# A change to a kernel

A Trainium2 kernel in Tile. Each change is traced through the code before it is run; then its result is given, and at the end why.

## The inputs

From the reference program:

~~~python
D_MODEL = 1024
BATCH = 1
SEQ = 512
DEPTH = 1
D_MIX = D_MODEL
GDN_HEADS = 4
GDN_HEAD_DIM = 128
GDN_WIDTH = GDN_HEADS * GDN_HEAD_DIM
CONV_WIDTH = 5
CHUNK = 64
SWA_HEADS = 8
SWA_HEAD_DIM = 64
SWA_WIDTH = SWA_HEADS * SWA_HEAD_DIM
DILATION_PATTERNS = ((128, 1), (512, 4), (2048, 16))
BAND_BLOCK = 64
REL_BUCKETS = 32
REL_MAX_DISTANCE = 1024
D_FF = 2816
EPS = 1e-6
NEG_BIG = -1e30
SPLITS = (3 * GDN_WIDTH, GDN_WIDTH, 2 * GDN_HEADS, 2 * GDN_HEADS, 3 * SWA_WIDTH)
N_IN = sum(SPLITS)
kernel_name = "hybrid_gdn_dilated_swa_macaron"
_drawn_inputs = setup_inputs
def setup_inputs(seed: int = 0) -> dict:
    key = jax.random.key(seed)
    ks = jax.random.split(key, 24)
    f32 = jnp.float32
    def dense(k, shape, fan_in):
        return jax.random.normal(k, shape, f32) * (fan_in ** -0.5)
    def gain(k, shape):
        return 1.0 + 0.02 * jax.random.normal(k, shape, f32)
    x = jax.random.normal(ks[0], (BATCH, SEQ, D_MODEL), f32)
    ffn1_norm = gain(ks[1], (DEPTH, D_MODEL))
    ffn1_w_gate = dense(ks[2], (DEPTH, D_MODEL, D_FF), D_MODEL)
    ffn1_w_up = dense(ks[3], (DEPTH, D_MODEL, D_FF), D_MODEL)
    ffn1_w_down = dense(ks[4], (DEPTH, D_FF, D_MODEL), D_FF)
    mix_norm = gain(ks[5], (DEPTH, D_MODEL))
    w_in = dense(ks[6], (DEPTH, D_MODEL, N_IN), D_MODEL)
    conv_w = dense(ks[7], (DEPTH, 3 * GDN_WIDTH, CONV_WIDTH), CONV_WIDTH)
    a_log = jnp.log(jax.random.uniform(ks[8], (DEPTH, 2, GDN_HEADS), f32, 1.0, 16.0))
    dt = jnp.exp(jax.random.uniform(ks[9], (DEPTH, 2, GDN_HEADS), f32, math.log(1e-3), math.log(1e-1)))
    dt_bias = dt + jnp.log(-jnp.expm1(-dt))
    gdn_norm_w = gain(ks[10], (DEPTH, GDN_HEAD_DIM))
    q_norm_w = gain(ks[11], (DEPTH, SWA_HEAD_DIM))
    k_norm_w = gain(ks[12], (DEPTH, SWA_HEAD_DIM))
    rel_bias = 0.2 * jax.random.normal(ks[13], (REL_BUCKETS, SWA_HEADS), f32)
    w_out = dense(ks[14], (DEPTH, D_MIX, D_MODEL), D_MIX)
    ffn2_norm = gain(ks[15], (DEPTH, D_MODEL))
    ffn2_w_gate = dense(ks[16], (DEPTH, D_MODEL, D_FF), D_MODEL)
    ffn2_w_up = dense(ks[17], (DEPTH, D_MODEL, D_FF), D_MODEL)
    ffn2_w_down = dense(ks[18], (DEPTH, D_FF, D_MODEL), D_FF)
    final_norm = gain(ks[19], (DEPTH, D_MODEL))
    return {"x": x, "ffn1_norm": ffn1_norm, "ffn1_w_gate": ffn1_w_gate, "ffn1_w_up": ffn1_w_up,
            "ffn1_w_down": ffn1_w_down, "mix_norm": mix_norm, "w_in": w_in, "conv_w": conv_w,
            "a_log": a_log, "dt_bias": dt_bias, "gdn_norm_w": gdn_norm_w, "q_norm_w": q_norm_w,
            "k_norm_w": k_norm_w, "rel_bias": rel_bias, "w_out": w_out, "ffn2_norm": ffn2_norm,
            "ffn2_w_gate": ffn2_w_gate, "ffn2_w_up": ffn2_w_up, "ffn2_w_down": ffn2_w_down,
            "final_norm": final_norm}
def setup_inputs(seed=0):
    import zlib
    import numpy as np
    out = dict(_drawn_inputs(seed))
    spreads = {}
    factors = {'ffn1_norm': 5.608,
     'mix_norm': 4.291,
     'gdn_norm_w': 6.895,
     'q_norm_w': 8.0,
     'k_norm_w': 8.0,
     'rel_bias': 11.54,
     'ffn2_norm': 7.77,
     'final_norm': 8.043}
    for name, (base, spread) in spreads.items():
        noise = np.random.default_rng([zlib.crc32(name.encode()), seed]).standard_normal(out[name].shape)
        drawn = base * np.exp(spread * noise) if base else spread * noise
        out[name] = jnp.asarray(drawn.astype(out[name].dtype))
    for name, factor in factors.items():
        out[name] = (out[name] * factor).astype(out[name].dtype)
    return out
~~~

## The kernel

This version passes the check below. Parts that the changes do not touch are left out, as marked.

~~~python
import math
from contextlib import ExitStack
import numpy as np
import concourse.bass as bass
import concourse.tile as tile
from concourse import mybir
from concourse._compat import with_exitstack
F32 = mybir.dt.float32
F32R = mybir.dt.float32r
AF = mybir.ActivationFunctionType
ALU = mybir.AluOpType
AX = mybir.AxisListType
P = 128
T = 512
NKT = 8
NF = 22
NH = 4
NC = 4
SB = 32
EPS = 1e-6
NEG = -1e30
C_F1, C_MIX, C_F2, C_FIN = 0, 8, 16, 24
C_CONV = 32
C_GDN, C_QN, C_KN = 92, 93, 94
C_ALOG, C_DT = 95, 103
# ... lines 26 to 32 stand in the diff
    def _call(self, f, *a, **k):
        if self.fixed and self.last is not None:
            with self.tc.issue_after(self.last.ins):
                self.last = f(*a, **k)
        else:
            self.last = f(*a, **k)
        return self.last
    def matmul(self, *a, **k):
        return self._call(self.te.matmul, *a, **k)
    def transpose(self, *a, **k):
        return self._call(self.te.transpose, *a, **k)
def interleave(streams):
    due = {i: 0.0 for i in range(len(streams))}
    need, events, t = {}, {}, 0.0
    while due:
# ... lines 48 to 56 left out
        y = next(streams[i], None)
        if y is None:
            del due[i]
        elif y[0] == "set":
            events[y[1]] = t + y[2]
        elif y[0] == "need":
# ... lines 63 to 67 left out
def encoder_layer(ctx, tc, xT, gu1, dn1, win, wab, wo1, wo2, gu2, dn2, cols, relb, masks, onehot, lnc, sel, out):
    nc = tc.nc
    te, ve, se, gp, sy = PEQueue(tc, nc.tensor), nc.vector, nc.scalar, nc.gpsimd, nc.sync
    const = ctx.enter_context(tc.tile_pool(name="const", bufs=1))
    xp_ = ctx.enter_context(tc.tile_pool(name="xp", bufs=1))
    wp = ctx.enter_context(tc.tile_pool(name="wp", bufs=2))
    WF = {"pool": None}
    tp = ctx.enter_context(tc.tile_pool(name="tp", bufs=2))
    ps = ctx.enter_context(tc.tile_pool(name="ps", bufs=2, space=bass.MemoryType.PSUM))
    dr = ctx.enter_context(tc.tile_pool(name="dr", bufs=1, space=bass.MemoryType.DRAM))
    def pmm(name):
        return ps.tile([P, T], F32, tag="mm", name=name, bufs=2)
# ... lines 80 to 97 stand in the diff
        return xp_.tile([P, T], dt, tag=tag, name=name or tag)
    x = [slot(f"x{k}") for k in range(NKT)]
    xh, xl = [None] * NKT, [None] * NKT
    R = const.tile([P, T], F32, name="R")
    col = const.tile([P, N_COLS], F32, name="col")
    wqk = const.tile([P, 2], F32, name="wqk")
    mk = const.tile([P, N_MASK], F32, name="mk")
    ones = const.tile([P, P], F32, name="ones")
    eps = const.tile([P, 1], F32, name="eps")
    sy.dma_start(out=x[0], in_=xT[0])
    gp.dma_start(out=col, in_=cols)
    gp.memset(ones, 1.0)
    gp.memset(eps, EPS)
    ve.tensor_scalar(out=wqk[:, 0:1], in0=col[:, C_QN:C_QN + 1], scalar1=-0.0625, scalar2=None, op0=ALU.mult)
    ve.tensor_scalar(out=wqk[:, 1:2], in0=col[:, C_KN:C_KN + 1], scalar1=-0.5, scalar2=None, op0=ALU.mult)
    LE = "natural_log_exp_and_others"
    act = {"silu": [], "pre": None, "nm": 0}
    def silu(o, i):
        act["silu"].append(se.activation(o, i, AF.Silu))
    def preload():
        with ExitStack() as es:
            for i in act["silu"][-8:]:
                es.enter_context(tc.issue_after(i.ins))
            act["pre"] = se.preload_act_table_set(LE)
        act["silu"] = []
    def lx(*a, **k):
        with tc.issue_after(act["pre"].ins):
            return se.activation(*a, **k)
    cnt = [0]
    def wload(src, n, k, big=False, parts=1, then=None):
# ... lines 128 to 132 left out
        raw = pool.tile([P, sz], F32, tag=tg + "raw", name="wraw", bufs=br)
        hi = pool.tile([P, sz], F32R, tag=tg + "hi", name="whi", bufs=bs)
        lo = pool.tile([P, sz], F32R, tag=tg + "lo", name="wlo", bufs=bs)
        sv = src.rearrange("p a b -> p (a b)")
        cnt[0] += 1
        eng = ve if big and (cnt[0] % 2 or cnt[0] == 2) else gp
        for i in range(parts):
            s = slice(i * w // parts, (i + 1) * w // parts)
# ... lines 141 to 148 left out
            se.copy(hi[:, s], raw[:, s])
# ... lines 150 to 155 left out
        ve.tensor_tensor(out=o, in0=a, in1=b.bitcast(F32), op=ALU.subtract)
    def split(hi, lo, src):
        se.copy(hi, src)
        sub(lo, src, hi)
    def mm3(o, wh, wl, rh, rl, start, stop):
        te.matmul(o, lhsT=wh, rhs=rh, start=start, stop=False)
        te.matmul(o, lhsT=wh, rhs=rl, start=False, stop=False)
        act["mm"] = te.matmul(o, lhsT=wl, rhs=rh, start=False, stop=stop)
    def rsq(o, src, n, tag="sq"):
# ... lines 165 to 167 left out
        lx(o, src, AF.Ln, bias=eps, scale=1.0 / n)
        lx(o, o, AF.Exp, scale=-0.5)
        se.activation(a, o, AF.Square, scale=1.0 / math.sqrt(n))
        ve.scalar_tensor_tensor(out=a, in0=src, scalar=n * EPS, in1=a, op0=ALU.add, op1=ALU.mult)
        ve.scalar_tensor_tensor(out=o, in0=a, scalar=-3.0, in1=o, op0=ALU.add, op1=ALU.mult)
    class Norm:
        def __init__(self, ccol):
            self.acc = tmp("ssq", "ssq", bufs=1)
            self.c = ccol
        def add(self, k, do_split=True):
            self.sq(k)
            if do_split:
                self.split(k)
        def sq(self, k):
            if k == 0:
                se.activation(self.acc, x[0], AF.Square)
            else:
                sq = tmp("sq", "sq")
                se.activation(sq, x[k], AF.Square)
                gp.tensor_tensor(out=self.acc, in0=self.acc, in1=sq, op=ALU.add)
        def split(self, k):
            w = col[:, self.c + k:self.c + k + 1]
            xh[k], xl[k] = slot(f"xh{k}", dt=F32R), slot(f"xl{k}", dt=F32R)
            self.last = se.mul(xh[k], x[k], w)
# ... lines 192 to 198 stand in the diff
            ve.tensor_scalar(out=R, in0=R, scalar1=-0.5, scalar2=None, op0=ALU.mult)
    def ffn(gu, dn, norm, nxt, then=None, late=False):
        with tc.tile_pool(name="wf", bufs=2, reuse_waits="tile") as wf, \
                tc.tile_pool(name="hp", bufs=1, reuse_waits="tile") as hp:
            WF["pool"] = wf
            hh = [hp.tile([P, T], F32R, name=f"hh{f}") for f in range(NF)]
            hl = [hp.tile([P, T], F32R, name=f"hl{f}") for f in range(NF)]
            for f in range(NF):
                pg, pu = palt("pg"), palt("pu")
                for j, pt in ((0, pg), (1, pu)):
                    if f == 0 and late:
                        for u in (0, 4):
                            wh, wl = wload(gu[f, j, :, u:u + 4], 4, P)
                            for k in range(u, u + 4):
                                mm3(pt, wh[:, k - u], wl[:, k - u], xh[k], xl[k], k == 0, k == NKT - 1)
                        continue
                    first = then if f == 0 and j == 0 else None
                    wh, wl = wload(gu[f, j], NKT, P, True, 2 if first else 1, first)
                    for k in range(NKT):
                        mm3(pt, wh[:, k], wl[:, k], xh[k], xl[k], k == 0, k == NKT - 1)
                if f == 0:
                    if then is not None or late:
                        with tc.issue_after(norm.last.ins):
                            for k in range(NKT):
                                norm.sq(k)
# ... lines 224 to 230 left out
            for d in range(NKT):
                pd = palt("pd")
                for f0, n in ((0, 8), (8, 8), (16, 6)):
                    wh, wl = wload(dn[d, :, f0:f0 + n], n, P, True)
                    for i in range(n):
                        f = f0 + i
                        mm3(pd, wh[:, i], wl[:, i], hh[f], hl[f], f == 0, f == NF - 1)
                ve.scalar_tensor_tensor(out=x[d], in0=pd, scalar=0.5, in1=x[d], op0=ALU.mult, op1=ALU.add)
# ... lines 239 to 245 left out
    ident = mk[:, M_ID:M_ID + P]
# ... lines 247 to 255 left out
    with ExitStack() as mctx:
        mp = mctx.enter_context(tc.tile_pool(name="mp", bufs=1, reuse_waits="tile"))
        def mt(shape, name, tag=None, dt=F32, bufs=1):
            return mp.tile(shape, dt, name=name, tag=tag or name, bufs=bufs)
# ... lines 260 to 267 left out
        def run(g):
            for _ in g:
                pass
        te.fixed = True
        def bias():
            rb = mt([32, 8], "rb")
            gp.dma_start(out=rb, in_=relb)
            for i in range(2):
# ... lines 276 to 280 left out
                pv = pat("pv")
# ... lines 282 to 295 left out
        qT = mt([P, NH, T], "qT")
        kT = mt([P, NH, T], "kT")
        ktok = mt([P, NH, NC, P], "ktok")
        vtok = mt([P, NH, NC, P], "vtok")
        M = [mt([P, NH * NC, P], f"M{d}") for d in range(2)]
        def conv(j, dst):
            pt = pmm("pc")
            yield from proj(pt, j)
# ... lines 304 to 306 left out
            ve.tensor_tensor(out=xp[:, 2:T + 2], in0=pt, in1=R, op=ALU.mult)
            cw = C_CONV + j * 5
            se.mul(dst, xp[:, 0:T], col[:, cw:cw + 1])
            for t in range(1, 5):
                ve.scalar_tensor_tensor(out=dst, in0=xp[:, t:t + T], scalar=col[:, cw + t:cw + t + 1], in1=dst,
                                        op0=ALU.mult, op1=ALU.add)
        def to_tok(srcT, dst):
            pt = pat("ptr")
            for c in range(NC):
                te.transpose(out=pt[:, c * P:(c + 1) * P], in_=srcT[:, c * P:(c + 1) * P], identity=ident)
            se.copy(dst.rearrange("p c d -> p (c d)"), pt)
        sm = mctx.enter_context(tc.tile_pool(name="sm", bufs=1, reuse_waits="tile"))
        def smt(n):
            return sm.tile([P, 32], F32, name=n)
        def v8(t):
            return t.rearrange("p (c h) -> p c h", c=NC)
        def dhc(t):
            return t.rearrange("p (d h c) -> p d h c", d=2, h=NH)
        vb = {}
        def proj_v(pr):
            pt = pfl("pvb")
            yield from proj(pt, 24 + pr)
            u = tmp("g", "vbT")
            ve.tensor_tensor(out=u, in0=pt, in1=R, op=ALU.mult)
            yield 0.0, 1.5
            ptv = pat("ptv")
            for c in range(NC):
                te.transpose(out=ptv[:, c * P:(c + 1) * P], in_=u[:, c * P:(c + 1) * P], identity=ident)
            for hh in range(2):
                t = slot(f"x{2 * pr + hh}", "vb", F32R).rearrange("p (j e) -> p j e", j=4)
                src = ptv.rearrange("p (j e) -> p j e", j=4)[:, :, hh * 64:(hh + 1) * 64]
                se.copy(t[:, :, 0:64], src)
                sub(t[:, :, 64:128], src, t[:, :, 0:64])
                vb[2 * pr + hh] = t
            yield 0.43, 0.0
        k0 = conv(4, kT[:, 0])
        for _ in range(4):
            next(k0)
        n2.rstd()
        run(k0)
        run(conv(0, qT[:, 0]))
        v0 = proj_v(0)
        for _ in range(4):
# ... lines 350 to 356 stand in the diff
        ve.tensor_copy(abT, pabT[:, 0:64])
        abv = abT.rearrange("p (c s h) -> p c s h", c=NC, s=2)
        av, bv = abv[:, :, 0, :], abv[:, :, 1, :]
        gt = mt([P, T], "gt", tag="ql")
        a_t, ax, y, s_, s2, acc, bx, by = (gt[:, 32 * i:32 * i + 32] for i in range(8))
        g0 = s2
        beta = smt("beta")
        ea = sm.tile([P, 8], F32, name="ea")
        lx(ea, col[:, C_ALOG:C_ALOG + 8], AF.Exp)
        ve.tensor_tensor(out=v8(a_t), in0=av, in1=col[:, C_DT:C_DT + 8].unsqueeze(1).broadcast_to([P, NC, 8]), op=ALU.add)
        ve.scalar_tensor_tensor(out=ax, in0=a_t, scalar=-1.0, in1=a_t, op0=ALU.mult, op1=ALU.max)
        lx(y, ax, AF.Exp, scale=-1.0)
        ve.tensor_scalar(out=s_, in0=y, scalar1=2.0, scalar2=None, op0=ALU.add)
        ve.reciprocal(s_, s_)
        ve.tensor_tensor(out=s_, in0=s_, in1=y, op=ALU.mult)
        ve.tensor_tensor(out=s2, in0=s_, in1=s_, op=ALU.mult)
        ve.tensor_scalar(out=acc, in0=s2, scalar1=2.0 / 19.0, scalar2=2.0 / 17.0, op0=ALU.mult, op1=ALU.add)
        for n in (15, 13, 11, 9, 7, 5, 3, 1):
            ve.tensor_tensor(out=acc, in0=acc, in1=s2, op=ALU.mult)
            ve.tensor_scalar(out=acc, in0=acc, scalar1=2.0 / n, scalar2=None, op0=ALU.add)
        ve.tensor_tensor(out=acc, in0=acc, in1=s_, op=ALU.mult)
        ve.scalar_tensor_tensor(out=acc, in0=a_t, scalar=0.0, in1=acc, op0=ALU.max, op1=ALU.add)
        ve.scalar_tensor_tensor(out=v8(g0), in0=v8(acc), scalar=-1.0,
                                in1=ea.unsqueeze(1).broadcast_to([P, NC, 8]), op0=ALU.mult, op1=ALU.mult)
        ve.scalar_tensor_tensor(out=v8(bx), in0=bv, scalar=-1.0, in1=bv, op0=ALU.mult, op1=ALU.max)
        lx(by, bx, AF.Exp, scale=-1.0)
        ve.tensor_scalar(out=v8(bx), in0=bv, scalar1=0.0, scalar2=None, op0=ALU.min)
        lx(bx, bx, AF.Exp)
        ve.tensor_scalar(out=by, in0=by, scalar1=1.0, scalar2=None, op0=ALU.add)
        ve.reciprocal(by, by)
        ve.tensor_tensor(out=bx, in0=bx, in1=by, op=ALU.mult)
        g = smt("g")
        for d in range(2):
            for src, dst in ((g0, g), (bx, beta)):
                ve.tensor_copy(dhc(dst)[:, d], v8(src)[:, :, d * NH:(d + 1) * NH].rearrange("p c h -> p h c"))
        run(conv(5, kT[:, 1]))
        run(v0)
        bias()
# ... lines 395 to 401 stand in the diff
                          start=True, stop=True)
        cs = sm.tile([P, 96], F32, name="cs")
        act["dexp"] = lx(cs, pcs[:, 0:96], AF.Exp)
        neg_eg, c1, bdec = smt("neg_eg"), smt("c1"), smt("bdec")
        ve.tensor_scalar(out=neg_eg, in0=cs[:, 0:32], scalar1=-1.0, scalar2=None, op0=ALU.mult)
        def sc(t, d, h, c, base=0):
            i = base + d * 16 + h * 4 + c
            return t[:, i:i + 1]
        def decay(h):
            for d in range(2):
                gb = mt([P, T], "gb", tag="L", bufs=3)
                for c in range(NC):
                    if d:
                        se.mul(gb[:, c * P:(c + 1) * P], INC[d], sc(g, d, h, c))
# ... lines 416 to 422 stand in the diff
            with tc.issue_after(act["dexp"].ins):
                silu(t, t)
        zs_d = dr.tile([NH, P, T], F32, name="zs_d")
        def proj_z(h):
            pt = pfl("pz")
            yield from proj(pt, 12 + h)
            z = tmp("g", "z")
            ve.tensor_tensor(out=z, in0=pt, in1=R, op=ALU.mult)
            silu1(z)
            sy.dma_start(out=zs_d[h], in_=z)
        int_d = dr.tile([NC, P, 8, P], F32, name="int_d")
        D1 = dr.tile([2, 16, 4, SB * SB], F32, name="D1")
        ZA = dr.tile([2, 16, 4, SB * SB], F32, name="ZA")
        ZB = dr.tile([2, 16, 4, SB * SB], F32, name="ZB")
        wk = sm.tile([P, 16], F32, name="wk")
        wq = sm.tile([P, 16], F32, name="wq")
        n2k = sm.tile([P, 16], F32, name="n2k")
        def gram_in(h):
            sqs = []
            for t in (kT, qT):
                silu1(t[:, h])
                sq = tmp("sq", "sq2")
                se.activation(sq, t[:, h], AF.Square)
                sqs.append(sq)
# ... lines 447 to 463 stand in the diff
            for c in range(NC):
                s = slice(c * P, (c + 1) * P)
                te.matmul(pkq[:, s], lhsT=kT[:, h, s], rhs=qT[:, h, s], start=True, stop=True)
            for d in range(2):
                decv = M[d][:, h * NC:(h + 1) * NC, :]
                itr = tmp("u", "itr").rearrange("p (c i) -> p c i", c=NC)
                itv = itr if d == 0 else itr[:, ::-1, :]
                ve.tensor_tensor(out=itv, in0=pkq.rearrange("p (c i) -> p c i", c=NC),
                                 in1=INC[d].unsqueeze(1).broadcast_to([P, NC, P]), op=ALU.mult)
                gp.tensor_tensor(out=itv, in0=itv, in1=decv, op=ALU.mult)
                sy.dma_start(out=int_d[:, :, d * NH + h, :].rearrange("s p i -> p s i"), in_=itr)
                for c in range(NC):
                    ve.scalar_tensor_tensor(out=decv[:, c, :], in0=pkk[:, c * P:(c + 1) * P],
                                            scalar=sc(c1, d, h, c), in1=decv[:, c, :], op0=ALU.mult, op1=ALU.mult)
        decay(0)
        decay(1)
        run(conv(6, kT[:, 2]))
        decay(2)
        decay(3)
        sqs = gram_in(0)
        run(conv(2, qT[:, 2]))
        gram(0, sqs)
        sqs = gram_in(1)
        run(conv(7, kT[:, 3]))
        gram(1, sqs)
        sqs = gram_in(2)
        run(conv(3, qT[:, 3]))
        gram(2, sqs)
        v1 = proj_v(1)
        for _ in range(4):
            next(v1)
        sqs = gram_in(3)
        gram(3, sqs)
        run(v1)
        for d in range(2):
            for b in range(4):
                s = slice(b * SB, (b + 1) * SB)
                sy.dma_start(out=D1[d, :, b, :].rearrange("m (r c) -> r m c", r=SB), in_=M[d][s, :, s])
        for d in range(2):
            for p2 in range(2):
                l0, h0 = p2 * 64, p2 * 64 + SB
                r0, c0 = (h0, l0) if d == 0 else (l0, h0)
                gp.memset(M[d][r0:r0 + SB, :, c0:c0 + SB], 0.0)
            r0, c0 = (64, 0) if d == 0 else (0, 64)
            gp.memset(M[d][r0:r0 + 64, :, c0:c0 + 64], 0.0)
        ivn, hlf, t16 = sm.tile([P, 16], F32, name="ivn"), sm.tile([P, 16], F32, name="hlf"), sm.tile([P, 16], F32, name="t16")
        gp.memset(hlf, 0.5)
        gp.tensor_tensor(out=ivn, in0=wk, in1=hlf, op=ALU.pow)
        ve.reciprocal(t16, ivn)
        ve.tensor_tensor(out=t16, in0=t16, in1=wk, op=ALU.mult)
        ve.tensor_tensor(out=ivn, in0=ivn, in1=t16, op=ALU.add)
        pend = {}
        def proj_pair_qk(pr):
            ts = pend[pr] = []
            for isq in (True, False):
                pt = pmm("pqk")
# ... lines 520 to 522 left out
                sq = tmp("sq", "sq4")
                se.activation(sq, t, AF.Square)
                ts.append((isq, t, sq))
        def proj_pair_n(pr):
# ... lines 527 to 529 left out
            for isq, t, sq in ts:
# ... lines 531 to 534 left out
                rs = tmp("g", "rsb")
                rsq(rs, pn, 64.0)
                n = mt([P, T], "qn" if isq else "kn")
                ve.scalar_tensor_tensor(out=n[:, ::-1] if isq else n, in0=t,
                                        scalar=wqk[:, 0:1] if isq else wqk[:, 1:2], in1=rs, op0=ALU.mult, op1=ALU.mult)
                qkn[isq] = n
            yield ("set", f"norm{pr}", 6.0)
        qkn = {}
        def split_pair():
            qn, kn = qkn[True], qkn[False]
            QA = [mt([P, T], f"QA{i}", dt=F32R) for i in range(2)]
            KA = [mt([P, T], f"KA{i}", dt=F32R) for i in range(2)]
            ql = mt([P, T], "ql", dt=F32R)
            for i in range(2):
                me = slice(64 * i, 64 * i + 64)
                ot = slice(64 - 64 * i, 128 - 64 * i)
                se.copy(QA[i][me, :], qn[me, :])
                se.copy(KA[i][me, :], kn[me, :])
                ve.tensor_copy(QA[i][ot, :], qn[me, :])
                sub(KA[i][ot, :], kn[me, :], KA[i][me, :])
                sub(ql[me, :], qn[me, :], QA[i][me, :])
            return {True: QA, False: KA, "ql": ql}
        MM = mt([P, 2, SB, SB], "MM", tag="S2")
        ZZ = mt([P, 2, SB, SB], "ZZ", tag="S3")
        Mb, Mt, Zs, ZsT = MM[:, 0], MM[:, 1], ZZ[:, 0], ZZ[:, 1]
        stp = tmp("ssq", "stp", bufs=1)
# ... lines 561 to 564 left out
        gp.memset(Zs.rearrange("p r c -> p (r c)")[:, 0:SB * SB:SB + 1], 1.0)
        for s in range(SB - 1):
            nr, ncol = s + 1, SB - 1 - s
            ts = []
            for e in range(min(2, nr)):
                ne = (nr - e + 1) // 2
                t = stp[:, 256 * e:256 * e + ne * ncol].rearrange("p (r c) -> p r c", c=ncol)
                rs_ = slice(e, nr, 2)
                ve.tensor_tensor(out=t, in0=Zs[:, rs_, s:s + 1].broadcast_to([P, ne, ncol]),
                                 in1=Mt[:, s:s + 1, s + 1:SB].broadcast_to([P, ne, ncol]), op=ALU.mult)
                ts.append((rs_, t))
            for rs_, t in ts:
                ve.tensor_tensor(out=Zs[:, rs_, s + 1:SB], in0=Zs[:, rs_, s + 1:SB], in1=t, op=ALU.subtract)
# ... lines 578 to 580 left out
        ZTt = mt([P, 2, 16, 64], "ZT", tag="S4")
        ZT = [ZTt[:, d] for d in range(2)]
        for d in range(2):
            Zd, ZTd = (ZA, ZB) if d == 0 else (ZB, ZA)
            z0, z1 = ((0, SB), (SB, 64)) if d == 0 else ((SB, 64), (0, SB))
            for p2 in range(2):
                gp.memset(ZT[d][p2 * 64 + z0[0]:p2 * 64 + z0[1], :, z1[0]:z1[1]], 0.0)
            for b in range(4):
                s = slice(b * SB, (b + 1) * SB)
# ... lines 590 to 654 stand in the diff
            def vtr():
                h, vT = tr.pop(0)
                pt = pat("ptr")
                for c in range(NC):
                    te.transpose(out=pt[:, c * P:(c + 1) * P], in_=vT[:, c * P:(c + 1) * P], identity=ident)
                for c in range(NC):
                    ve.tensor_scalar(out=vtok[:, h, c, :], in0=pt[:, c * P:(c + 1) * P],
                                     scalar1=ivn[:, h * 4 + c:h * 4 + c + 1], scalar2=0.5, op0=ALU.mult, op1=ALU.mult)
                return 0.43, 0.0
            for h in range(NH):
                vT = mt([P, T], "vT", tag="L", bufs=3)
                yield from conv(8 + h, vT)
                silu1(vT)
                tr.append((h, vT))
# ... lines 669 to 677 left out
            yield ("set", "vtok", 2.0)
            yield from proj_pair_n(0)
            yield from proj_v(2)
            for pr in range(1, 4):
                yield from proj_pair_qk(pr)
                yield from proj_pair_n(pr)
                if pr == 1:
                    yield from proj_v(3)
# ... lines 686 to 692 stand in the diff
            its, rs, vds, vns = {}, {}, {}, {}
            order = sorted((10 * s + 5 * d + 2 * stage, s, d, stage) for s in range(NC) for d in range(2)
                           for stage in range(5))
            for _, s, d, stage in order:
                c = s if d == 0 else NC - 1 - s
                cc = slice(c * P, (c + 1) * P)
                if s % 2 == 0 and (d, stage) == (s // 2, 0):
                    it_ = mt([P, 2, 8, P], "int", tag="S2")
                    for i in range(2):
                        sy.dma_start(out=it_[:, i], in_=int_d[s + i])
                        its[s + i] = it_[:, i]
# ... lines 704 to 749 stand in the diff
        oh_, ol_ = [None] * 8, [None] * 8
        def o_post():
            ve.tensor_scalar(out=wq, in0=wq, scalar1=128.0 * EPS, scalar2=None, op0=ALU.mult)
            ve.scalar_tensor_tensor(out=ss_o, in0=ss_o, scalar=1.0 / 128.0, in1=wq, op0=ALU.mult, op1=ALU.add)
            lx(rs_o, ss_o, AF.Ln)
            lx(rs_o, rs_o, AF.Exp, scale=-0.5)
            ve.tensor_tensor(out=t16, in0=rs_o, in1=rs_o, op=ALU.mult)
            ve.tensor_tensor(out=t16, in0=t16, in1=ss_o, op=ALU.mult)
            ve.scalar_tensor_tensor(out=rs_o, in0=t16, scalar=-3.0, in1=rs_o, op0=ALU.add, op1=ALU.mult)
            zr = mt([P, NH, T], "zr", tag="M0")
            gp.dma_start(out=zr, in_=zs_d.rearrange("h p t -> p h t"))
            goh = mt([P, NH, T], "goh", tag="ktok", dt=F32R)
            gol = mt([P, NH, T], "gol", tag="vtok", dt=F32R)
            for h in range(NH):
                for c in range(NC):
                    i = h * 4 + c
                    o = otok[:, h, c, :]
# ... lines 767 to 775 stand in the diff
                yield 0.43, 3.0
            yield ("set", "opost", 3.0)
        mx = mt([P, 64], "mx")
        den = mt([P, 32], "den")
        rd_d = dr.tile([8, T], F32, name="rd_d")
        obs = []
        def fin(pr):
            oh_[4 + pr], ol_[4 + pr] = slot(f"xh{pr}", "oh", F32R), slot(f"xl{pr}", "ol", F32R)
            split(oh_[4 + pr], ol_[4 + pr], obs[pr])
        def att():
            S, PTs, ous = {}, {}, {}
            def score(n):
                pr, hh, it = n // 8, (n // 4) % 2, n % 4
                h, qk = 2 * pr + hh, S["qk"]
                me = slice(64 * hh, 64 * hh + 64)
                ts_ = slice(it * P, (it + 1) * P)
                if it == 0:
                    S["bw"] = mt([P, 896], "bw", bufs=2)
                    vsrc = vec_d[h:h + 1, :]
                    gp.dma_start(out=S["bw"], in_=bass.AP(tensor=vsrc.tensor, offset=vsrc.offset, ap=[[1, P], [1, 896]]))
                pS = pfl("pS")
                te.matmul(pS, lhsT=qk[True][hh][:, ts_], rhs=qk[False][hh], start=True, stop=False)
                te.matmul(pS, lhsT=qk["ql"][me, ts_], rhs=qk[False][hh][me, :], start=False, stop=True)
                L = S[n] = mt([P, T], "L", bufs=3)
                ve.tensor_tensor_reduce(out=L, in0=pS, in1=S["bw"][:, 128 * it:128 * it + T], op0=ALU.add, op1=ALU.max,
                                        scale=1.0, scalar=NEG, accum_out=mx[:, n:n + 1])
                ve.tensor_scalar(out=mx[:, 32 + n:33 + n], in0=mx[:, n:n + 1], scalar1=-1.0, scalar2=None, op0=ALU.mult)
                lx(L, L, AF.Exp, bias=mx[:, 32 + n:33 + n], accum_out=den[:, n:n + 1])
            def flip(n):
                half = (n // 2) % 2
                if n % 2 == 0:
                    PTs[n // 2] = mt([P, 2, 4, 256], "PT", tag="PT" if half == 0 else "S3", dt=F32R)
                PTh, PTl = PTs[n // 2][:, 0], PTs[n // 2][:, 1]
                L = S.pop(n)
                pT = pat("pT")
                for jt in range(4):
                    te.transpose(out=pT[:, jt * P:(jt + 1) * P], in_=L[:, jt * P:(jt + 1) * P], identity=ident)
                pTv = pT.rearrange("p (j i) -> p j i", j=4)
                d_ = slice((n % 2) * P, (n % 2 + 1) * P)
                se.copy(PTh[:, :, d_], pTv)
                sub(PTl[:, :, d_], pTv, PTh[:, :, d_])
            def mix(n2):
                h, half = n2 // 2, n2 % 2
                pr, hh = h // 2, h % 2
                me = slice(64 * hh, 64 * hh + 64)
                if n2 % 4 == 0:
                    ous[pr] = tmp("xp", "ou", T + 4)[:, 0:T]
# ... lines 823 to 836 stand in the diff
                pdt = pat("pdt")
                te.transpose(out=pdt[0:8, 0:P], in_=dsl, identity=ident)
                dT = tmp("sq", "dT")[0:8, 0:P]
                ve.tensor_copy(dT, pdt[0:8, 0:P])
                gp.dma_start(out=rd_d[2 * pr:2 * pr + 2, :].rearrange("h (i t) -> (h i) t", i=4), in_=dT)
                rdb = tmp("u", "rdb")
                for hh in range(2):
                    rs_ = rd_d[2 * pr + hh:2 * pr + hh + 1, :]
                    gp.dma_start(out=rdb[64 * hh:64 * hh + 64, :],
                                 in_=bass.AP(tensor=rs_.tensor, offset=rs_.offset, ap=[[0, 64], [1, T]]))
                ob = slot(f"x{2 * pr}", "ob")
                ve.tensor_tensor(out=ob[:, ::-1], in0=ous[pr], in1=rdb, op=ALU.mult)
                obs.append(ob)
            for n in range(32 + 3):
# ... lines 851 to 861 left out
                if n >= 3 and (n - 3) % 2:
                    mix((n - 3) // 2)
                    yield 0.75, 0.0
                    if (n - 3) % 8 == 7:
                        pr = (n - 3) // 8
                        close(pr)
                        yield 0.1, 0.0
                        if pr == 2:
# ... lines 870 to 873 left out
                        if pr >= 2:
                            fin(pr)
                yield 0.0, ATG
        n3 = Norm(C_F2)
        xa = []
        def out_a():
            yield ("need", "opost")
            yield ("need", "fin")
            for i in range(2):
                xa.append(mt([P, 4, T], f"xa{i}", tag=("kT", "qT")[i]))
                gp.dma_start(out=xa[i], in_=x_d[4 * i:4 * i + 4].rearrange("k p t -> p k t"))
            for d in range(NKT):
                pd = pmm("pd")
# ... lines 887 to 895 left out
        te.fixed = False
        for d in range(NKT):
            x[d] = slot(f"x{d}")
            pd = palt("pout")
# ... lines 900 to 911 left out
        ve.scalar_tensor_tensor(out=y, in0=x[d], scalar=col[:, C_FIN + d:C_FIN + d + 1], in1=R, op0=ALU.mult, op1=ALU.mult)
        (sy, se)[d % 2].dma_start(out=out[d], in_=y)
def _bucket(rel):
# ... lines 915 to 917 left out
    me = nb // 2
# ... lines 919 to 963 left out
def kernel(**inputs):
# ... lines 965 to 968 left out
    args = [nc.dram_tensor("in_" + n, arrays[n].shape, mybir.dt.from_np(arrays[n].dtype), kind="ExternalInput").ap()
            for n in _NAMES]
    args.append(nc.dram_tensor("out_y", (NKT, P, T), F32, kind="ExternalOutput").ap())
# ... lines 972 to 976 left out
~~~

## The check

Each version is built for the chip and then run in the instruction-level simulator with its race detector on. The run must end, and the outputs must be finite and agree with the reference within bounds. A version can fail by a data race, a semaphore race, a deadlock, NaN or inf, wrong values, a read of memory that it has not written, or a refusal by the build. The simulator fills memory that was never written with NaN and refuses most reads of bytes that still belong to an earlier tile. Tile gives a tile its slot at its first write; tiles of one tag take their slots in the order in which the code first writes them, while other ready work may be reordered; a deadlock over slots is found when the kernel is built. The race detector takes semaphore waits and drains, with what follows from them, as order. Queue order serves between TensorE's matmuls and transposes, except in the row-tile case below; on another engine it does not order a compute instruction's write after an earlier compute instruction's read, whatever the distance. It also counts as data races, when nothing orders them, two engines on one PSUM bank and 32-partition quadrant, reads included; two matmuls from different row tiles of one tiling mode into one bank and quadrant; and two Pool instructions in which different Q7 cores both read or both write the same 16 partitions, the cores being counted from each operand's start partition. A wait on an engine's compute instruction covers its earlier compute instructions. Most reads of SBUF or PSUM bytes last written under another tensor's name are refused, padding included.

## Change 1, to the kernel above

~~~diff
--- before.py
+++ after.py
@@ -26,7 +26,7 @@
 N_COLS = 111
 M_TLE, M_TGE, M_TGT, M_TLT, M_ID, M_BLK = 0, 128, 256, 384, 512, 640
 N_MASK = 768
-LV0, LVG, SCG, ATG = 60,2,2,1
+LV0, LVG, SCG, ATG = 45,0.5,0.8,1
 class PEQueue:
     def __init__(self, tc, te):
         self.tc, self.te, self.fixed, self.last = tc, te, False, None
@@ -80,18 +80,15 @@
     def pfl(name):
         return ps.tile([P, T], F32, tag="fl", name=name, bufs=2)
     def pat(name):
-        return ps.tile([P, T], F32, tag="at", name=name, bufs=2)
-    ring = ps.tile([P, T], F32, tag="g0", name="ring", bufs=1)
-    pov = ps.tile([P, T], F32, tag="g1", name="pov", bufs=1)
-    rpos = [0]
-    def pg1(name):
-        i = rpos[0] % 4
-        rpos[0] += 1
-        return ring[:, i * P:(i + 1) * P]
+        return ps.tile([P, T], F32, tag="at", name=name, bufs=1)
+    def pov(name):
+        return ps.tile([P, T], F32, tag="ov", name=name, bufs=1)
+    def prg(name):
+        return ps.tile([P, T], F32, tag="rg", name=name, bufs=2)
     nalt = [0]
     def palt(name):
         nalt[0] += 1
-        return (pmm, pfl, pat)[nalt[0] % 3](name)
+        return (pmm, pfl, prg)[nalt[0] % 3](name)
     def tmp(tag, name, n=T, dt=F32, bufs=2):
         return tp.tile([P, n], dt, tag=tag, name=name, bufs=bufs)
     def slot(tag, name=None, dt=F32):
@@ -192,7 +189,7 @@
             ve.scalar_tensor_tensor(out=xl[k], in0=x[k], scalar=w, in1=xh[k].bitcast(F32),
                                     op0=ALU.mult, op1=ALU.subtract)
         def rstd(self):
-            pr = pat("pr")
+            pr = pov("pr")
             te.matmul(pr, lhsT=ones, rhs=self.acc, start=True, stop=True)
             preload()
             rsq(R, pr, 1024.0)
@@ -350,7 +347,7 @@
             next(v0)
         ab = tmp("u", "ab")[0:32, :]
         ve.tensor_tensor(out=ab, in0=pab[0:32, :], in1=R[0:32, :], op=ALU.mult)
-        pabT = pg1("pabT")
+        pabT = prg("pabT")
         for c in range(NC):
             te.matmul(pabT[:, c * 16:(c + 1) * 16], lhsT=ab[:, c * P:(c + 1) * P], rhs=sel_s, start=True, stop=True)
         abT = sm.tile([P, 64], F32, name="abT")
@@ -395,7 +392,7 @@
         run(conv(1, qT[:, 1]))
         INC = (mk[:, M_TLE:M_TLE + P], mk[:, M_TGE:M_TGE + P])
         EXC = (mk[:, M_TGT:M_TGT + P], mk[:, M_TLT:M_TLT + P])
-        pcs = pg1("pcs")
+        pcs = prg("pcs")
         for d in range(2):
             for i, lt in enumerate((INC[d], EXC[d], ones)):
                 te.matmul(pcs[:, i * 32 + d * 16:i * 32 + d * 16 + 16], lhsT=lt, rhs=g[:, d * 16:(d + 1) * 16],
@@ -416,7 +413,7 @@
                     else:
                         ve.tensor_scalar(out=gb[:, c * P:(c + 1) * P], in0=INC[d], scalar1=sc(g, d, h, c), scalar2=None,
                                          op0=ALU.mult)
-                pdc = pat("pdc")
+                pdc = (pat, pov)[d]("pdc")
                 te.matmul(pdc, lhsT=EXC[d], rhs=gb, start=True, stop=True)
                 act["dexp"] = lx(M[d][:, h * NC:(h + 1) * NC, :].rearrange("p c i -> p (c i)"), pdc, AF.Exp)
         def silu1(t):
@@ -447,17 +444,19 @@
             return sqs
         def gram(h, sqs):
             hc = slice(h * 4, h * 4 + 4)
-            for sq, w in zip(sqs, (wk, wq)):
-                pss = pg1("pss")
+            pss = prg("pss")
+            for i, sq in enumerate(sqs):
                 for c in range(NC):
-                    te.matmul(pss[:, c:c + 1], lhsT=sq[:, c * P:(c + 1) * P], rhs=ones[:, 0:1], start=True, stop=True)
-                ve.tensor_scalar(out=w[:, hc], in0=pss[:, 0:4], scalar1=EPS, scalar2=None, op0=ALU.add)
+                    te.matmul(pss[:, 4 * i + c:4 * i + c + 1], lhsT=sq[:, c * P:(c + 1) * P], rhs=ones[:, 0:1],
+                              start=True, stop=True)
+            for i, w in enumerate((wk, wq)):
+                ve.tensor_scalar(out=w[:, hc], in0=pss[:, 4 * i:4 * i + 4], scalar1=EPS, scalar2=None, op0=ALU.add)
             ve.reciprocal(n2k[:, hc], wk[:, hc])
             ve.tensor_tensor(out=dhc(c1)[:, :, h], in0=dhc(beta)[:, :, h],
                              in1=n2k[:, hc].unsqueeze(1).broadcast_to([P, 2, NC]), op=ALU.mult)
             ve.tensor_tensor(out=dhc(bdec)[:, :, h], in0=dhc(c1)[:, :, h], in1=dhc(cs[:, 32:64])[:, :, h], op=ALU.mult)
             to_tok(kT[:, h], ktok[:, h])
-            pkk, pkq = pat("pkk"), pat("pkq")
+            pkk, pkq = prg("pkk"), pov("pkq")
             for c in range(NC):
                 s = slice(c * P, (c + 1) * P)
                 te.matmul(pkk[:, s], lhsT=kT[:, h, s], rhs=kT[:, h, s], start=True, stop=True)
@@ -590,65 +589,88 @@
                 sb = slice((b % 2) * SB, (b % 2) * SB + SB)
                 sy.dma_start(out=M[d][s, :, s], in_=Zd[d, :, b, :].rearrange("m (r c) -> r m c", r=SB))
                 sy.dma_start(out=ZT[d][s, :, sb], in_=ZTd[d, :, b, :].rearrange("m (r c) -> r m c", r=SB))
-        def level_a(d, p2, q):
-            l0, h0 = p2 * 64, p2 * 64 + SB
-            src, dst = (l0, h0) if d == 0 else (h0, l0)
-            ss, ds_ = slice(src, src + SB), slice(dst, dst + SB)
-            sT = slice(src % 64, src % 64 + SB)
-            ms = slice(q * 4, q * 4 + 4)
-            pl = pg1("pl")
-            for i in range(4):
-                m = q * 4 + i
-                te.matmul(pl[ds_, i * SB:(i + 1) * SB], lhsT=M[d][ss, m, ds_], rhs=ZT[d][ss, m, sT],
-                          start=True, stop=True, tile_position=(src, dst))
-            tt = mt([P, P], "tt", tag="vd", bufs=4)
-            se.copy(tt[ds_, :], pl[ds_, :])
-            yield
-            pd = pg1("pl2")
-            for i in range(4):
-                m = q * 4 + i
-                cs_ = slice(i * SB, (i + 1) * SB)
-                te.matmul(pd[ss, cs_], lhsT=tt[ds_, cs_], rhs=M[d][ds_, m, ds_],
-                          start=True, stop=True, tile_position=(dst, src))
-                if p2 == d:
-                    te.matmul(pd[ds_, cs_], lhsT=M[d][ds_, m, ds_], rhs=tt[ds_, cs_],
-                              start=True, stop=True, tile_position=(dst, dst))
-            ve.tensor_scalar(out=M[d][ss, ms, ds_], in0=pd[ss, :].rearrange("p (m c) -> p m c", m=4),
-                             scalar1=-1.0, scalar2=None, op0=ALU.mult)
-            if p2 == d:
-                ve.tensor_scalar(out=ZT[d][ds_, ms, sT], in0=pd[ds_, :].rearrange("p (m c) -> p m c", m=4),
-                                 scalar1=-1.0, scalar2=None, op0=ALU.mult)
-        def level_b(d, q):
-            src, dst = (0, 64) if d == 0 else (64, 0)
-            ss, ds_ = slice(src, src + 64), slice(dst, dst + 64)
-            pl = pg1("pl3")
-            for i in range(2):
-                m = q * 2 + i
-                te.matmul(pl[ds_, i * 64:(i + 1) * 64], lhsT=M[d][ss, m, ds_], rhs=ZT[d][ss, m, :],
-                          start=True, stop=True, tile_position=(src, dst))
-            tt = mt([P, P], "tt", tag="vd", bufs=4)
-            se.copy(tt[ds_, :], pl[ds_, :])
-            yield
-            pd = pg1("pl4")
-            for i in range(2):
-                m = q * 2 + i
-                te.matmul(pd[ss, i * 64:(i + 1) * 64], lhsT=tt[ds_, i * 64:(i + 1) * 64], rhs=M[d][ds_, m, ds_],
-                          start=True, stop=True, tile_position=(dst, src))
-            ve.tensor_scalar(out=M[d][ss, q * 2:q * 2 + 2, ds_], in0=pd[ss, :].rearrange("p (m c) -> p m c", m=2),
-                             scalar1=-1.0, scalar2=None, op0=ALU.mult)
+        def level_a1(tt, q):
+            pl = prg("pl")
+            for p2 in range(2):
+                for d in range(2):
+                    l0, h0 = p2 * 64, p2 * 64 + SB
+                    src, dst = (l0, h0) if d == 0 else (h0, l0)
+                    ss, ds_ = slice(src, src + SB), slice(dst, dst + SB)
+                    sT = slice(src % 64, src % 64 + SB)
+                    for i in range(8):
+                        m = q * 8 + i
+                        te.matmul(pl[ds_, i * SB:(i + 1) * SB], lhsT=M[d][ss, m, ds_], rhs=ZT[d][ss, m, sT],
+                                  start=True, stop=True, tile_position=(src, dst))
+            se.mul(tt, pl[:, 0:256], -1.0)
+        def level_a2(tt, q):
+            ms = slice(q * 8, q * 8 + 8)
+            pd, pe = prg("pl2"), prg("pl5")
+            ev = []
+            for p2 in range(2):
+                for d in range(2):
+                    l0, h0 = p2 * 64, p2 * 64 + SB
+                    src, dst = (l0, h0) if d == 0 else (h0, l0)
+                    ss, ds_ = slice(src, src + SB), slice(dst, dst + SB)
+                    sT = slice(src % 64, src % 64 + SB)
+                    for i in range(8):
+                        m = q * 8 + i
+                        cs_ = slice(i * SB, (i + 1) * SB)
+                        te.matmul(pd[ss, cs_], lhsT=tt[ds_, cs_], rhs=M[d][ds_, m, ds_],
+                                  start=True, stop=True, tile_position=(dst, src))
+                        if p2 == d:
+                            te.matmul(pe[ds_, cs_], lhsT=M[d][ds_, m, ds_], rhs=tt[ds_, cs_],
+                                      start=True, stop=True, tile_position=(dst, dst))
+                    ev.append((M[d][ss, ms, ds_], pd[ss, 0:256]))
+                    if p2 == d:
+                        ev.append((ZT[d][ds_, ms, sT], pe[ds_, 0:256]))
+            for i, (o, p) in enumerate(ev):
+                p = p.rearrange("p (m c) -> p m c", m=8)
+                if i % 2:
+                    se.copy(o, p)
+                else:
+                    ve.tensor_copy(o, p)
+        def level_b1(tt, q):
+            pl = prg("pl3")
+            for d in range(2):
+                src, dst = (0, 64) if d == 0 else (64, 0)
+                ss, ds_ = slice(src, src + 64), slice(dst, dst + 64)
+                for i in range(8):
+                    m = q * 8 + i
+                    te.matmul(pl[ds_, i * 64:(i + 1) * 64], lhsT=M[d][ss, m, ds_], rhs=ZT[d][ss, m, :],
+                              start=True, stop=True, tile_position=(src, dst))
+            se.mul(tt, pl, -1.0)
+        def level_b2(tt, q):
+            pd = prg("pl4")
+            for d in range(2):
+                src, dst = (0, 64) if d == 0 else (64, 0)
+                ss, ds_ = slice(src, src + 64), slice(dst, dst + 64)
+                for i in range(8):
+                    m = q * 8 + i
+                    te.matmul(pd[ss, i * 64:(i + 1) * 64], lhsT=tt[ds_, i * 64:(i + 1) * 64], rhs=M[d][ds_, m, ds_],
+                              start=True, stop=True, tile_position=(dst, src))
+            for d in range(2):
+                src, dst = (0, 64) if d == 0 else (64, 0)
+                ss, ds_ = slice(src, src + 64), slice(dst, dst + 64)
+                o, p = M[d][ss, q * 8:q * 8 + 8, ds_], pd[ss, :].rearrange("p (m c) -> p m c", m=8)
+                if d:
+                    se.copy(o, p)
+                else:
+                    ve.tensor_copy(o, p)
         def levels():
             yield 0.0, LV0
-            for q in range(8):
-                if q < 4:
-                    gens = [level_a(d, p2, q) for p2 in range(2) for d in range(2)]
-                else:
-                    gens = [level_b(d, 2 * (q - 4) + e) for e in range(2) for d in range(2)]
-                for g_ in gens:
-                    next(g_)
-                yield 0.85, LVG
-                for g_ in gens:
-                    run(g_)
-                yield 1.1, LVG
+            tts = mt([P, 4, T], "tts", tag="S2")
+            for q in range(2):
+                level_a1(tts[:, q, 0:256], q)
+                yield 1.7, LVG
+            for q in range(2):
+                level_a2(tts[:, q, 0:256], q)
+                yield 2.5, LVG
+            for q in range(2):
+                level_b1(tts[:, 2 + q], q)
+                yield 1.7, LVG
+            for q in range(2):
+                level_b2(tts[:, 2 + q], q)
+                yield 1.7, LVG
             yield from scan()
         def proj_x():
             tr = []
@@ -686,7 +708,7 @@
             yield ("set", "proj", 0.0)
             yield from out_a()
         otok = mt([P, NH, NC, P], "otok", tag="S4")
-        st = [[mt([P, P], f"st{d}{h}") for h in range(NH)] for d in range(2)]
+        st = [mt([P, NH, P], f"st{d}") for d in range(2)]
         ss_o = sm.tile([P, 16], F32, name="ss_o")
         def scan():
             yield ("need", "vtok")
@@ -704,46 +726,55 @@
                 if (stage < 2 and s == 0) or (stage == 3 and s == NC - 1):
                     continue
                 first = s < NC // 2
+                pt = prg("ps")
                 for h in range(NH):
-                    o = otok[:, h, c, :]
                     m = h * NC + c
-                    p = pg1("ps")
+                    p = pt[:, h * P:(h + 1) * P]
                     if stage == 0:
-                        te.matmul(p, lhsT=kT[:, h, cc], rhs=st[d][h], start=True, stop=True)
-                        rs[d, h] = mt([P, P], "r", bufs=4)
-                        ve.scalar_tensor_tensor(out=rs[d, h], in0=p, scalar=sc(neg_eg, d, h, c),
-                                                in1=vtok[:, h, c, :], op0=ALU.mult, op1=ALU.add)
+                        te.matmul(p, lhsT=kT[:, h, cc], rhs=st[d][:, h], start=True, stop=True)
                     elif stage == 1:
-                        te.matmul(p, lhsT=qT[:, h, cc], rhs=st[d][h], start=True, stop=True)
-                        if first:
-                            ve.tensor_scalar(out=o, in0=p, scalar1=sc(cs, d, h, c), scalar2=None, op0=ALU.mult)
-                        else:
-                            ve.scalar_tensor_tensor(out=o, in0=p, scalar=sc(cs, d, h, c), in1=o,
-                                                    op0=ALU.mult, op1=ALU.add)
+                        te.matmul(p, lhsT=qT[:, h, cc], rhs=st[d][:, h], start=True, stop=True)
                     elif stage == 2:
-                        te.matmul(p, lhsT=M[d][:, m, :], rhs=rs[d, h] if s else vtok[:, h, c, :],
-                                  start=True, stop=True)
-                        if s < NC - 1:
-                            vds[d, h] = mt([P, P], "vd", bufs=4)
-                            se.mul(vds[d, h], p, sc(bdec, d, h, c))
-                        vns[d, h] = mt([P, P], "vn", bufs=4)
-                        se.mul(vns[d, h], p, sc(c1, d, h, c))
+                        te.matmul(p, lhsT=M[d][:, m, :], rhs=rs[d, h] if s else vtok[:, h, c, :], start=True, stop=True)
                     elif stage == 3:
                         te.matmul(p, lhsT=ktok[:, h, c, :], rhs=vds[d, h], start=True, stop=True)
-                        if s == 0:
-                            ve.tensor_copy(st[d][h], p)
-                        else:
-                            ve.scalar_tensor_tensor(out=st[d][h], in0=st[d][h], scalar=sc(cs, d, h, c, 64),
-                                                    in1=p, op0=ALU.mult, op1=ALU.add)
                     else:
                         te.matmul(p, lhsT=its[s][:, d * NH + h, :], rhs=vns[d, h], start=True, stop=True)
-                        if s == 0:
-                            ve.tensor_copy(o, p)
-                        else:
-                            ve.tensor_tensor(out=o, in0=o, in1=p, op=ALU.add)
-                        if not first:
+                p4 = pt.rearrange("p (h e) -> p h e", h=NH)
+                o4 = otok[:, :, c, :]
+                for h in range(NH):
+                    p, o = pt[:, h * P:(h + 1) * P], otok[:, h, c, :]
+                    if stage == 0:
+                        rs[d, h] = mt([P, P], "r", bufs=4)
+                        ve.scalar_tensor_tensor(out=rs[d, h], in0=p, scalar=sc(neg_eg, d, h, c), in1=vtok[:, h, c, :],
+                                                op0=ALU.mult, op1=ALU.add)
+                    elif stage == 1 and not first:
+                        ve.scalar_tensor_tensor(out=o, in0=p, scalar=sc(cs, d, h, c), in1=o, op0=ALU.mult, op1=ALU.add)
+                    elif stage == 2 and s < NC - 1:
+                        vds[d, h] = mt([P, P], "vd", bufs=4)
+                        se.mul(vds[d, h], p, sc(bdec, d, h, c))
+                    elif stage == 3 and s > 0:
+                        ve.scalar_tensor_tensor(out=st[d][:, h], in0=st[d][:, h], scalar=sc(cs, d, h, c, 64), in1=p,
+                                                op0=ALU.mult, op1=ALU.add)
+                if stage == 1 and first:
+                    ve.tensor_tensor(out=o4, in0=p4, in1=dhc(cs[:, 0:32])[:, d, :, c:c + 1].broadcast_to([P, NH, P]),
+                                     op=ALU.mult)
+                elif stage == 2:
+                    for h in range(NH):
+                        vns[d, h] = mt([P, P], "vn", bufs=4)
+                        se.mul(vns[d, h], pt[:, h * P:(h + 1) * P], sc(c1, d, h, c))
+                elif stage == 3 and s == 0:
+                    ve.tensor_copy(st[d], p4)
+                elif stage == 4:
+                    if s == 0:
+                        ve.tensor_copy(o4, p4)
+                    else:
+                        ve.tensor_tensor(out=o4, in0=o4, in1=p4, op=ALU.add)
+                    if not first:
+                        for h in range(NH):
                             i = h * 4 + c
-                            se.activation(p, o, AF.Square, accum_out=ss_o[:, i:i + 1])
+                            se.activation(pt[:, h * P:(h + 1) * P], otok[:, h, c, :], AF.Square,
+                                          accum_out=ss_o[:, i:i + 1])
                 yield 0.85, SCG
             yield from o_post()
         rs_o = sm.tile([P, 16], F32, name="rs_o")
@@ -767,9 +798,10 @@
                     ve.tensor_scalar(out=o, in0=o, scalar1=rs_o[:, i:i + 1], scalar2=-0.5, op0=ALU.mult, op1=ALU.mult)
             yield 0.0, 6.0
             for h in range(NH):
+                pt = prg("pto")
                 for c in range(NC):
-                    te.transpose(out=ring[:, c * P:(c + 1) * P], in_=otok[:, h, c, :], identity=ident)
-                ve.scalar_tensor_tensor(out=zr[:, h], in0=ring, scalar=col[:, C_GDN:C_GDN + 1], in1=zr[:, h],
+                    te.transpose(out=pt[:, c * P:(c + 1) * P], in_=otok[:, h, c, :], identity=ident)
+                ve.scalar_tensor_tensor(out=zr[:, h], in0=pt, scalar=col[:, C_GDN:C_GDN + 1], in1=zr[:, h],
                                         op0=ALU.mult, op1=ALU.mult)
                 oh_[h], ol_[h] = goh[:, h], gol[:, h]
                 split(oh_[h], ol_[h], zr[:, h])
@@ -823,14 +855,15 @@
                 ou = ous[pr]
                 PTh, PTl = PTs[n2][:, 0], PTs.pop(n2)[:, 1]
                 hs = slice(half * 256, half * 256 + 256)
+                pv = pov("pov")[:, 0:256]
                 for jt in range(4):
                     if jt < 3:
-                        te.matmul(pov[:, hs], lhsT=vb[h][:, jt, :], rhs=PTh[:, jt, :], start=(jt == 0), stop=False)
-                    te.matmul(pov[0:64, hs], lhsT=vb[h][:, jt, 0:64], rhs=PTl[:, jt, :], start=False, stop=False)
-                te.matmul(pov[:, hs], lhsT=vb[h][:, 3, :], rhs=PTh[:, 3, :], start=False, stop=True)
+                        te.matmul(pv, lhsT=vb[h][:, jt, :], rhs=PTh[:, jt, :], start=(jt == 0), stop=False)
+                    te.matmul(pv[0:64, :], lhsT=vb[h][:, jt, 0:64], rhs=PTl[:, jt, :], start=False, stop=False)
+                te.matmul(pv, lhsT=vb[h][:, 3, :], rhs=PTh[:, 3, :], start=False, stop=True)
                 tl = tmp("sq", "tl")
-                se.copy(tl[0:64, 0:256], pov[64:128, hs])
-                ve.tensor_tensor(out=ou[me, hs], in0=pov[0:64, hs], in1=tl[0:64, 0:256], op=ALU.add)
+                se.copy(tl[0:64, 0:256], pv[64:128, :])
+                ve.tensor_tensor(out=ou[me, hs], in0=pv[0:64, :], in1=tl[0:64, 0:256], op=ALU.add)
             def close(pr):
                 dsl = den[:, pr * 8:(pr + 1) * 8]
                 ve.reciprocal(dsl, dsl)
~~~

### Trace

1. Hunks in order.
- Pacing constants LV0, LVG, SCG alter the order in which `interleave` traces streams.
- PSUM: `ring`, persistent `pov` and `pg1` go; tag "at" drops to one buffer; "ov" (1) and "rg" (2) are new; `palt` uses `prg`.
- `rstd` uses `pov`; `pabT`, `pcs` use `prg`; `pdc` alternates `pat`/`pov`.
- `gram`: one `pss` for both squares; `pkk` in rg, `pkq` in ov.
- Levels: one 512-column tile for both directions, negation moved into `tt`, new `tts` on tag S2, new tile `pe`.
- `st` becomes one tile per direction.
- Scan: four heads share one bank; some evacuations batched.
- `o_post` transposes into `prg`; `mix` takes a fresh `pov` tile.

2. PSUM space. The tags are mm 2, fl 2, at 1, ov 1, rg 2, together 8. Each tile is 512 x 4 = 2048 bytes, one bank. Eight banks exist, so this fits exactly.

3. `level_a1`, row tiles. Do two row tiles meet in one bank and quadrant? (p2,d) = (0,0): src 0, dst 32. (0,1): src 32, dst 0. (1,0): src 64, dst 96. (1,1): src 96, dst 64. Output quadrants are 1, 0, 3, 2, each fed by one row tile. The eight matmuls fill columns 0 to 255 in every quadrant, so `se.mul(tt, pl[:, 0:256], -1.0)` reads only written bytes.

4. `level_a2`. `pd[ss]` gets quadrant 0 from row 32, 1 from row 0, 2 from row 96, 3 from row 64. The second product goes to `pe`: quadrant 1 from row 32 for (0,0), quadrant 2 from row 64 for (1,1). Only those two quadrants of `pe` are read. In `ev`, VectorE takes pd quadrants 0, 1, 3 and ScalarE takes pd quadrant 2 and both parts of `pe`. The Trainium skill's PSUM page puts collisions per bank and quadrant; these differ, and PE writes precede by tracked dependency.

5. Signs and blocks. Before, pd = tt^T M and was scaled by -1. Now tt = -pl, and a plain copy gives the same negative value. The same holds for `pe` into ZT. For q=0, m runs 0 to 7; for q=1, 8 to 15, all 16 blocks. Views `[32, 8, 32]` match 256 columns.

6. `level_b1`/`level_b2`. d=0: src 0, dst 64; d=1: src 64, dst 0. In pl3, quadrants 2 and 3 come from row tile 0, and quadrants 0 and 1 from row tile 64. 8 x 64 = 512 columns fill the bank. `ZT[d][ss, m, :]` needs its off-diagonal part: d=0 uses the low half, updated at p2=0; d=1 the high half, updated at p2=1. Both came from `level_a2`. Negation again moves once.

7. `tts`. 4 x 512 x 4 = 8192 bytes; MM is 2 x 32 x 32 x 4 = 8192; `int` is 2 x 8 x 128 x 4 = 8192. The S2 slot does not grow. First writes are MM, tts, then int in the scan, after `level_b2`. Each successor waits for the readers of its predecessor, none of which stands behind it. Columns 256 to 511 of parts 0 and 1 are neither written nor read.

8. rg slots. Could a third rg tile be needed while two are held? `level_a2` takes both; both are evacuated before its yield. In `gram`, `pss` is consumed before `pkk`; `pkk` and `pkq` are on different tags. No printed generator yields with an rg tile unread. `palt` in `ffn` holds `pg` and `pu` on different tags.

9. `gram` values. Columns 4i+c give 0 to 7, `wk` reads 0:4 and `wq` 4:8, in the order of `(kT, qT)`. Later `start=True` matmuls clear written-bits, not data, by the PSUM page, so single-shot columns survive.

10. Scan, s=0: stages 0 and 1 are skipped before `prg("ps")`. Stage 2 writes four heads from `vtok`, then `vds`, then `vns`. Stage 3 copies p4 `[P,4,128]` into `st[d]`. Stage 4 copies into `otok[:, :, c, :]`. s=1: stage 1 multiplies by `dhc(cs[:, 0:32])[:, d, :, c:c+1]`, index d*16+h*4+c, the same as `sc(cs, d, h, c)`. Only one input is PSUM.

11. Scan, middle and last. For c=2, d=1, s=1 stage 1 has key 17, d=0, s=2 stage 1 has key 22, d=1, s=1 stage 4 has key 23, and d=0, s=2 stage 4 has key 28; the write precedes all three adds, and the square follows all. At s=3 stage 3 is skipped and `vds` is not made. `Square` overwrites `pt` after the add reads it, a tracked write after read.

12. Four-buffer tags: `r` for d=0, s=1 is written at key 10 and read at 14, before d=1 writes at 15. `vd`: written 4, read 6, next written 9. `vn`: written 4, read 8, next 9. No cycle.

13. `mix`. The first matmul starts all 128 partitions of `pv`; later ones accumulate on columns 0 to 255, with `[0:64]` inside started quadrants. The ScalarE copy reads 64 to 127 and VectorE reads 0 to 63. A new `pov` waits for both. `o_post` fills all four column blocks before VectorE reads.

14. One "at" buffer. Can its reader depend on a later PE instruction? `flip` needs a PT slot freed by `mix` two pairs earlier, already issued. `vtr`, `to_tok` and `proj_v` read at once. `close` copies `pdt` into `tmp("sq", "dT")`, and tag sq also holds the two `sq4` tiles across yields of `proj_pair_qk`. If `close` fell between the second `sq4` and its matmuls, and `pn` used "at", a cycle could form. The tag of `pn` and the yields there stand in left-out lines; nothing printed establishes it.

15. Early levels. With LV0 at 45, `levels` may be traced earlier, but M and ZT dependencies are tracked and `scan` keeps its "vtok" need. `zr` on M0, `goh` on ktok and `otok` on S4 follow their predecessors' readers.

16. Weighing. No fault is shown. The riskiest new access is the packed level bank with several row tiles; it closes because `ds_` and `ss` give each row tile its own quadrant. The remaining doubt is step 14 under the new pacing. The forecast is a pass.

Verdict before the run: it passes the check (chance of passing: 80 in 100).

### Result

The version passed the check.

## Why change 1 passed

A near version failed with a data race:

~~~text
PsumBankConflict: PSUM bank conflict (core 0): PE WRITE(pl2_4073) and the earlier PE WRITE(pl2_4073) both use PSUM bank 3, partitions 32-63, and nothing orders them: the earlier instruction is PE instruction #2260 and engine PE is only synchronized with PE instructions through #2200. PSUM collision: two Tensor Engine matmuls from different row tiles (stationary operands at SBUF partitions 32 and 0, tiling mode 32x32) write the same PSUM bank quadrant (partitions 32-63 and 32-63) without ordering. The PE array runs different row tiles of one tiling mode concurrently; on trn2 this is NRT error 1004 (PSUM_COLLISION) at 4 or more fp32 columns per matmul and silently wrong sums at 1-2 columns.
[cut]
~~~

From that version to this one:

~~~diff
--- before.py
+++ after.py
@@ -605,5 +605,5 @@
         def level_a2(tt, q):
             ms = slice(q * 8, q * 8 + 8)
-            pd = prg("pl2")
+            pd, pe = prg("pl2"), prg("pl5")
             ev = []
             for p2 in range(2):
@@ -619,9 +619,9 @@
                                   start=True, stop=True, tile_position=(dst, src))
                         if p2 == d:
-                            te.matmul(pd[ds_, 256 + i * SB:256 + (i + 1) * SB], lhsT=M[d][ds_, m, ds_], rhs=tt[ds_, cs_],
+                            te.matmul(pe[ds_, cs_], lhsT=M[d][ds_, m, ds_], rhs=tt[ds_, cs_],
                                       start=True, stop=True, tile_position=(dst, dst))
                     ev.append((M[d][ss, ms, ds_], pd[ss, 0:256]))
                     if p2 == d:
-                        ev.append((ZT[d][ds_, ms, sT], pd[ds_, 256:512]))
+                        ev.append((ZT[d][ds_, ms, sT], pe[ds_, 0:256]))
             for i, (o, p) in enumerate(ev):
                 p = p.rearrange("p (m c) -> p m c", m=8)
~~~

The place most easily broken is the packing of four (p2, d) blocks into one bank in `level_a2`. Within that tile, `pd[ss, cs_]` gives each quadrant one row tile: quadrant 0 from row 32, 1 from row 0, 2 from row 96, 3 from row 64. The second product lands on `ds_` with `tile_position=(dst, dst)`, a different row tile from the one that owns that quadrant of `pd`. The line `pd, pe = prg("pl2"), prg("pl5")` gives it another bank, where quadrant 1 is fed only from row 32 and quadrant 2 only from row 64.

The near version wrote that product to `pd[ds_, 256 + i * SB:256 + (i + 1) * SB]`. For (0,0) this puts row tile 32 into partitions 32-63. The next block, (0,1), writes `pd[ss, cs_]` into the same partitions from row tile 0. The message names exactly that: tile `pl2_4073`, partitions 32-63, stationary operands at 32 and 0. By the printed lines, quadrant 2 would mix row tiles 96 and 64 likewise; no message shows it.

The deciding rule is in the message and the PSUM skill page: different row tiles of one tiling mode may not write one bank and quadrant unordered, even in disjoint columns. The old kernel used separate `pg1` writes into one `ring`, with few blocks in each call.

The trace in hindsight. The forecast was right. Step 4 decided it: it lists the row tile behind each quadrant of `pd` and `pe`, and the recount agrees, as do the engines assigned through `ev`. Step 6 covers `level_b2` in its heading but lists quadrants only for pl3; the printed lines give pl4 quadrants 0 and 1 from row 64 and quadrants 2 and 3 from row 0, so it closes too. Step 14 rested on left-out lines for the tag of `pn` and its yields; the result settles that this version has no such deadlock under the new pacing. The result also settles the simulator side of the early levels in step 15. The chip behaviour is not run.

To carry over. When small tiled matmuls are packed into one PSUM bank, list the row tile of every write for each 32-partition quadrant; disjoint columns do not separate two row tiles, while a second bank does.
